# A change to a kernel

A Trainium2 kernel in Tile for eight cores. Each change is traced through the code before it is run; then its result is given, and at the end why.

## The inputs

From the reference program:

~~~python
D_MODEL = 1024
BATCH = 1
SEQ = 256
DEPTH = 2
GRID_W = 64
CTX_LEN = 256
M_HEADS = 4
M_HEAD_DIM = 128
M_WIDTH = M_HEADS * M_HEAD_DIM
M_CHUNK = 128
M_CONV = 5
MLA_HEADS = 8
MLA_Q_RANK = 256
MLA_KV_RANK = 128
MLA_NOPE = 64
MLA_ROPE = 32
MLA_V = 64
MLA_QK = MLA_NOPE + MLA_ROPE
G_HEADS = 8
G_KV_HEADS = 2
G_HEAD_DIM = 64
N_BRANCH = 3
BRANCH_W = 512
D_FF = 2816
Q_BLOCK = 128
ROPE_THETA = 10000.0
EPS = 1e-6
IN_SPLITS = (M_WIDTH, M_WIDTH, M_WIDTH, M_WIDTH, 4 * M_HEADS,
             MLA_Q_RANK, MLA_KV_RANK, MLA_ROPE,
             G_HEADS * G_HEAD_DIM, G_KV_HEADS * G_HEAD_DIM, G_KV_HEADS * G_HEAD_DIM,
             N_BRANCH * D_MODEL)
D_IN = sum(IN_SPLITS)
kernel_name = 'hybrid_mlstm_mla_gqa_prefix_block'
_drawn_inputs = setup_float32
def setup_float32(seed: int = 0) -> dict:
    key = jax.random.key(0)
    ks = jax.random.split(key, 24)
    f32 = jnp.float32
    D = D_MODEL
    def nrm(k, shape, scale):
        return jax.random.normal(k, shape, f32) * scale
    def gain(k, shape):
        return 1.0 + 0.02 * jax.random.normal(k, shape, f32)
    gk = jax.random.split(ks[8], 4)
    b_mgate = jnp.stack([
        nrm(gk[0], (DEPTH, M_HEADS), 0.1),
        jax.random.uniform(gk[1], (DEPTH, M_HEADS), f32, 3.0, 6.0),
        nrm(gk[2], (DEPTH, M_HEADS), 0.1),
        jax.random.uniform(gk[3], (DEPTH, M_HEADS), f32, 3.0, 6.0),
    ], axis=1)
    return {
        'x': nrm(ks[0], (BATCH, SEQ, D), 1.0),
        'c': nrm(ks[1], (BATCH, D), 1.0),
        'ctx': nrm(ks[2], (BATCH, CTX_LEN, D), 1.0),
        'c_ctx': nrm(ks[3], (D,), 1.0),
        'w_mod': nrm(ks[4], (DEPTH, D, 9 * D), 0.5 * D ** -0.5),
        'b_mod': nrm(ks[5], (DEPTH, 9 * D), 0.01),
        'g_norm': gain(ks[6], (DEPTH, 3, D)),
        'w_ffn_in': nrm(ks[7], (DEPTH, 2, D, 2 * D_FF), D ** -0.5),
        'w_ffn_out': nrm(ks[9], (DEPTH, 2, D_FF, D), D_FF ** -0.5),
        'w_in': nrm(ks[10], (DEPTH, D, D_IN), D ** -0.5),
        'b_mgate': b_mgate,
        'w_conv': nrm(ks[11], (DEPTH, M_CONV, 1, 2 * M_WIDTH), M_CONV ** -0.5),
        'g_mhead': gain(ks[12], (DEPTH, M_WIDTH)),
        'g_cq': gain(ks[13], (DEPTH, MLA_Q_RANK)),
        'g_ckv': gain(ks[14], (DEPTH, MLA_KV_RANK)),
        'w_uq': nrm(ks[15], (DEPTH, MLA_Q_RANK, MLA_HEADS * MLA_QK), MLA_Q_RANK ** -0.5),
        'w_ukv': nrm(ks[16], (DEPTH, MLA_KV_RANK, MLA_HEADS * (MLA_NOPE + MLA_V)), MLA_KV_RANK ** -0.5),
        'g_q_mla': gain(ks[17], (DEPTH, MLA_QK)),
        'g_k_mla': gain(ks[18], (DEPTH, MLA_QK)),
        'g_q_gqa': gain(ks[19], (DEPTH, G_HEAD_DIM)),
        'g_k_gqa': gain(ks[20], (DEPTH, G_HEAD_DIM)),
        'w_branch': nrm(ks[21], (DEPTH, N_BRANCH, BRANCH_W, D), BRANCH_W ** -0.5),
        'w_out': nrm(ks[22], (DEPTH, D, D), D ** -0.5),
    }
def setup_float32(seed=0):
    import zlib
    import numpy as np
    out = dict(_drawn_inputs(seed))
    spreads = {}
    factors = {'b_mod': 5.123,
     'g_norm': 8.0,
     'g_mhead': 44.571,
     'g_cq': 8.0,
     'g_ckv': 8.0,
     'g_q_mla': 8.0,
     'g_k_mla': 8.0,
     'g_q_gqa': 8.0,
     'g_k_gqa': 8.0}
    for name, (base, spread) in spreads.items():
        noise = np.random.default_rng([zlib.crc32(name.encode()), seed]).standard_normal(out[name].shape)
        drawn = base * np.exp(spread * noise) if base else spread * noise
        out[name] = __import__('jax').numpy.asarray(drawn.astype(out[name].dtype))
    for name, factor in factors.items():
        out[name] = (out[name] * factor).astype(out[name].dtype)
    return out
def setup_inputs():
    return {k: jnp.asarray(v).astype(jnp.bfloat16) for k, v in setup_float32(0).items()}
~~~

## The kernel

This version passes the check below. Parts that the changes do not touch are left out, as marked.

~~~python
import numpy as np
import concourse.bass as bass
from concourse import mybir
AF = mybir.ActivationFunctionType
ALU = mybir.AluOpType
AX = mybir.AxisListType
BF = mybir.dt.bfloat16
H = mybir.dt.float16
F32 = mybir.dt.float32
I32 = mybir.dt.int32
GRP = [list(range(8))]
EPS = 1e-6
# ... lines 13 to 23 left out
def _tables():
# ... lines 25 to 29 left out
    def cs(inv):
        ang = np.concatenate([rows * inv, cols * inv], axis=-1)
        c, s = np.cos(ang), np.sin(ang)
        C = np.concatenate([c, c], -1)
        S = np.concatenate([-s, s], -1)
        return [a.reshape(2, 128, -1).transpose(1, 0, 2).reshape(128, -1) for a in (C, S)]
    i = np.arange(128)
    ident = np.eye(128)
    up = (i[:, None] <= i[None, :]).astype(np.float32)
    lo = (i[:, None] >= i[None, :]).astype(np.float32)
    gC, gS = cs(inv_g)
    mC, mS = cs(inv_m)
    const = np.concatenate([ident, up, lo, gC, gS, mC, mS], axis=1).astype(np.float32)
    mask = np.zeros((2, 128, 2, 2, 128), np.float32)
# ... lines 44 to 46 left out
            q = 128 * p + i[None, :]
            mask[p, :, 0, j, :] = s <= q
            mask[p, :, 1, j, :] = s >= q
# ... lines 50 to 56 stand in the diff
        cst = es.enter_context(tc.sbuf_pool(name="cst", bufs=1))
        wm = es.enter_context(tc.sbuf_pool(name="wm", bufs=1))
        wf = es.enter_context(tc.sbuf_pool(name="wf", bufs=2))
        wi = es.enter_context(tc.sbuf_pool(name="wi", bufs=1))
# ... lines 61 to 70 left out
        class tmp:
            @staticmethod
            def tile(shape, dt, name):
                n = int(np.prod(shape[1:])) * mybir.dt.size(dt)
                for lim, pool, tag in pools:
                    if n <= lim:
                        return pool.tile(shape, dt, name=name, tag=tag or name)
                raise ValueError(name)
        psA = es.enter_context(tc.psum_pool(name="psA", bufs=6))
        psS = es.enter_context(tc.psum_pool(name="psS", bufs=2))
        def PA(shape, dt=F32):
            return psA.tile(shape, dt, name="pa", tag="pa")
        def PB(shape, dt=F32):
            return psA.tile(shape, dt, name="pa", tag="pa")
        def PS(shape, dt=F32):
            return psS.tile(shape, dt, name="pss", tag="pss")
        last = {}
        def TT(out, a, b, op):
            last["V"] = V.tensor_tensor(out, a, b, op)
        def STT(out, a, s, b, op0, op1):
            last["V"] = V.scalar_tensor_tensor(out, a, s, b, op0, op1)
        def TS(out, a, s1, s2, op0, op1=None):
            if op1 is None:
# ... lines 94 to 109 stand in the diff
                (s,) = cc.sems
                inc = cc.remote_dma_broadcast_einops(dst, src, remote_sem=s, **kw)
                cc.wait_inc(s, inc, acquire=[dst])
        def allgather(dst, src, stream):
            bcast(dst, src, stream, repeat="R p f -> S p R f")
        def gather_tok(dst, src, stream):
            bcast(dst[:].rearrange("p k (r t) -> p k r t", r=8), src[:], stream, repeat="R p k t -> S p k R t")
        def alltoall(dst, src, stream):
            bcast(dst, src, stream, rearrange="R p S f -> S p R f")
        def rsqrt(v, shape, nm):
            y = tmp.tile(shape, F32, name="rq_y" + nm)
            G.tensor_tensor(y[:], v, nhalf[0 : shape[0], 0 : shape[1]], ALU.pow)
# ... lines 122 to 125 left out
        def load(out, in_, depth=None):
# ... lines 127 to 129 left out
            if depth:
                fly = 0
                for e, m in reversed(bulk):
                    fly += m
                    if fly > depth:
                        tc.add_manual_dep(i.ins, e, mybir.DependencyInfo(DC.Sync, DR.DATA), reason="paced load")
# ... lines 136 to 152 left out
        SP.dma_start(out=cv[:, 0, :], in_=ins["c_ctx"][:].rearrange("(p k) -> p k", k=8))
        A.dma_start(out=cv[:, 1, :], in_=ins["c"][0, :].rearrange("(p k) -> p k", k=8))
# ... lines 155 to 161 left out
        A.dma_start(out=tab[:, 0:128], in_=tab_d[:, 0:128])
        A.dma_start(out=xt[0][:], in_=ins["ctx"][0])
        SP.dma_start(out=xt[1][:], in_=ins["x"][0])
        prow = cst.tile([48, 128], BF, name="prow")
        SP.dma_start(out=prow[:], in_=ins["g_norm"][:].rearrange("l n (t c) -> (l n t) c", c=128))
        brow = cst.tile([72, 2, 128], BF, name="brow")
        SP.dma_start(out=brow[:], in_=ins["b_mod"][:].rearrange("l (t c) -> t l c", c=128))
# ... lines 169 to 186 left out
        gC = tab[:, 384:512].rearrange("p (t d) -> p t d", t=2)
        gS = tab[:, 512:640].rearrange("p (t d) -> p t d", t=2)
        mC = tab[:, 640:704].rearrange("p (t d) -> p t d", t=2)
        mS = tab[:, 704:768].rearrange("p (t d) -> p t d", t=2)
        idb = cst.tile([128, 128], BF, name="idb")
        V.tensor_copy(idb[:], ident)
        idh = cst.tile([128, 128], H, name="idh")
# ... lines 194 to 233 left out
        mods = {}
# ... lines 235 to 243 left out
        def finish_mods(l, j0, j1, view):
            n = j1 - j0
            full = cst.tile([128, n, 8, 2], F32, name="mf%d_%d" % (l, j0))
            TT(
                full[:].rearrange("p j t s -> p (j t) s"),
                view,
                bT[:, l, 8 * j0 : 8 * j1].unsqueeze(2).to_broadcast([128, n * 8, 2]),
                ALU.add,
            )
            for j in range(j0, j1):
                v = full[:, j - j0]
                if j % 3 == 1:
                    o = cst.tile([128, 8, 2], F32, name="mA%d_%d" % (l, j))
                    gn = par[:, (l * 3 + j // 3) * 8 : (l * 3 + j // 3) * 8 + 8].unsqueeze(2).to_broadcast([128, 8, 2])
                    STT(o[:], v, 1.0, gn, ALU.add, ALU.mult)
                    mods[l, j] = o[:]
                elif j % 3 == 2:
                    o = cst.tile([128, 8, 2], F32, name="mG%d_%d" % (l, j))
                    TS(o[:], v, 0.5 if j == 5 else 8.0, None, ALU.mult)
                    mods[l, j] = o[:]
                else:
                    mods[l, j] = v
        d01 = mod_mm(lambda k, i: wm01[:, k, 128 * i : 128 * i + 128], 2, "a")
        finish_mods(0, 0, 2, d01[:].rearrange("p r (i s) -> p (r i) s", s=2))
        def small_params():
            load(tab[:, 128:NT], tab_d[:, 128:NT])
            prow2 = cst.tile([26, 128], BF, name="prow2")
# ... lines 271 to 277 left out
            gm_q = cst.tile([128, 2, 2, 96], BF, name="gmq")
            gg_q = cst.tile([128, 2, 2, 64], BF, name="ggq")
# ... lines 280 to 284 left out
            bgr = cst.tile([128, 2, 4, 4], BF, name="bgr")
            load(bgr[:], ins["b_mgate"][:].unsqueeze(0).to_broadcast([128, 2, 4, 4]))
            maskf = tmp.tile([128, 512], F32, name="maskf")
            load(maskf[:], mask_d[bass.ds(pid % 2, 1), :, :].rearrange("o p f -> p (o f)"))
            return prow2, gm_q, gg_q, gmh, bgr, maskf
        def small_compute(prow2, bgr, maskf):
            bg = cst.tile([128, 2, 4], F32, name="bg")
            V.tensor_copy(bg[:].rearrange("p l (g o) -> p (l g) o", o=1), bgr[:].rearrange("p l g h -> p (l g) h")[:, :, bass.ds(h_v, 1)])
            maskb = cst.tile([128, 2, 2, 128], H, name="maskb")
            V.tensor_copy(maskb[:].rearrange("p a b c -> p (a b c)"), maskf[:])
            pt2 = PS([128, 26], BF)
            PE.transpose(pt2[:], prow2[:], idb[0:26, 0:26])
            par2 = cst.tile([128, 26], F32, name="par2")
            V.tensor_copy(par2[:], pt2[:])
            return bg, maskb, par2
        def load_mixer(l):
            W = {}
            wqk = wi.tile([128, 8, 2, 128], BF, name="wqk")
# ... lines 303 to 335 left out
        def prep_mixer(l, W):
            V.tensor_copy(
                W["wt"][:, :, 192:196].unsqueeze(3),
                W["wg16"][:].rearrange("p k (g h) -> p k g h", g=4)[:, :, :, bass.ds(h_v, 1)],
            )
            for qk in range(2):
                for j in range(5):
                    c = 6 + 10 * qk + 5 * l + j
                    TS(W["dg"][:, qk, j, :], idb[:], par2[:, c : c + 1], None, ALU.mult)
        SN = ("c", "l")
        def tok_rsqrt(ps, n, nm):
            v = tmp.tile([32, n], F32, name="nv" + nm)
            TS(v[:], ps, EPS, None, ALU.add)
            r = rsqrt(v[:], [32, n], nm)
            return r
        def tok_bcast(r, n):
            pb = PS([128, n, 32])
            for i in range(n):
                mm(pb[:, i, :], r[:, i : i + 1].to_broadcast([32, 128]), ident[0:32, 0:32], True, True)
            return pb
        def norm_gen(s, Aj, Bj, out, key):
            xs = x[s]
            sq = tmp.tile([128, 8, 32], BF, name="sq")
# ... lines 359 to 370 stand in the diff
            h = act.tile([128, 8, 32], H, name="h" + SN[s])
            TT(h[:], t[:], Bj[:, :, s : s + 1].to_broadcast([128, 8, 32]), ALU.add)
# ... lines 373 to 383 stand in the diff
            t = tmp.tile([128, 8, 32], F32, name="ru")
            TT(t[:], ps[:], mods[gate][:, :, s : s + 1].to_broadcast([128, 8, 32]), ALU.mult)
            TT(x[s][:], x[s][:], t[:], ALU.add)
            if nxt:
                yield from norm_gen(s, mods[nxt[0], nxt[1] + 1], mods[nxt[0], nxt[1]], out, key)
        def out_proj(s, lhs, n_k, rhs, out, key, act_evac):
            src = act.tile([128, 8, 8, 32], H, name="osrc")
            for d2 in range(4):
# ... lines 392 to 395 left out
                o = src[:, :, 2 * d2 : 2 * d2 + 2, :].rearrange("p r e t -> p e r t")
                i = ps[:].rearrange("p e (r t) -> p e r t", r=8)
                if d2 in act_evac:
                    A.copy(o, i)
                else:
                    V.tensor_copy(o, i)
# ... lines 402 to 408 stand in the diff
            u = act.tile([128, 3, 256], H, name="u")
            for m in range(3):
                M = 128 if m < 2 else 96
                ps = PA([128, 2, 256])
                for ab in range(2):
                    for k in range(8):
                        mm(
                            ps[0:M, ab, :],
                            w1[:, k, ab, 128 * m : 128 * m + M],
                            hall[:, k, :],
                            k == 0,
                            k == 7,
                        )
                    if ab == 0:
# ... lines 423 to 432 stand in the diff
            yield from out_proj(s, lhs, 3, lambda k: u[0 : (128 if k < 2 else 96), k, :], out, key, (0, 1, 3))
        def latents_gen(l, s, hs, W, lat):
            h = hs[s][0]
            ps = PS([128, 4, 32])
            for m in range(4):
                M = 128 if m < 3 else 32
                for k in range(8):
                    mm(ps[0:M, m, :], W["wl"][:, k, 128 * m : 128 * m + M], h[:, k, :], k == 0, k == 7)
            sq = tmp.tile([128, 3, 32], BF, name="lsq")
            A.activation(sq[:, 0:2], ps[:, 0:2, :], AF.Square, scale=1.0 / 16)
            A.activation(sq[:, 2], ps[:, 2, :], AF.Square, scale=128 ** -0.5)
            lr = tmp.tile([128, 3, 32], F32, name="lr")
            A.copy(lr[:], ps[:, 0:3, :])
# ... lines 446 to 458 stand in the diff
                STT(lt[:, m, :], lr[:, m, :], par2[:, c : c + 1], r[:, 0 if m < 2 else 1, :], ALU.mult, ALU.mult)
# ... lines 460 to 466 stand in the diff
            V.memset(zp[:, :, 0:2], 0.0)
            V.memset(zp[:, :, 258:260], 0.0)
            ps = PA([128, 2, 256])
            qks = (1, 0) if queries else (1,)
            lo = 0 if queries else 1
            for qk in qks:
# ... lines 473 to 485 stand in the diff
            if queries:
                qT = act1.tile([128, 128], H, name="qT" + SN[s])
# ... lines 488 to 494 stand in the diff
            gt = act1.tile([128, 2, 4], F32, name="gt" + SN[s])
            V.memset(v1[:, :, 128:129], CQ)
            xn = act.tile([128, 2, 2, 64], F32, name="gxn")
            sq = tmp.tile([128, 2, 2, 64], F32, name="gsq")
            pts = []
            R[s].update(v1=v1, gv=gv, gt=gt)
            for t in range(2):
                pt_ = PA([128, 324])
                for k in range(8):
                    mm(pt_[:], hs[s][1][:, k, 128 * t : 128 * t + 128], W["wt"][:, k, :], k == 0, k == 7)
                A.activation(sq[:, t], pt_[:, 196:324].rearrange("p (a d) -> p a d", a=2), AF.Square, scale=0.125)
                TT(gt[:, t, :], pt_[:, 192:196], bg[:, l, :], ALU.add)
                A.activation(v1[:, t, 0:128], pt_[:, 0:128], AF.Copy, scale=CQ)
                V.tensor_copy(gv[:, t, :], pt_[:, 128:192])
# ... lines 509 to 524 stand in the diff
                for a in range(2):
                    STT(dst[:, t, a, :], pts[t][:, d * a : d * a + d], r[:, 2 * t + a : 2 * t + a + 1], gain[:, a, :], ALU.mult, ALU.mult)
            n = d - o
            if s == 1:
                hf = n // 2
# ... lines 530 to 539 stand in the diff
            return xb
        def qk_T(s, xb, d, nm, queries):
            ps = PB([128, 2, 256], H)
            lo = 0 if queries else 1
            for a in range(lo, 2):
                for t in range(2):
                    tr(ps[0:d, a, 128 * t : 128 * t + 128], xb[:, t, a, :], idh[:])
            qkT = act1.tile([128, 2, 256], H, name=nm + "qkT" + SN[s])
            A.copy(qkT[0:d, lo:2], ps[0:d, lo:2])
            return qkT[0:d, 0, :], qkT[0:d, 1, :]
        def mla_gen(l, s, lat, W, queries, R):
            lall = lat[s]
            xn = act.tile([128, 2, 2, 96], F32, name="mxn")
            sq = tmp.tile([128, 2, 2, 96], F32, name="msq")
            mv = act1.tile([128, 2, 64], H, name="mv" + SN[s])
            pts = []
            for t in range(2):
                ps = PB([128, 256])
                def L(c, n=128):
                    return lall[0:n, c, 128 * t : 128 * t + 128]
                mm(ps[:, 0:96], L(0), W["wuq"][:, 0, :], True, False)
                mm(ps[:, 0:96], L(1), W["wuq"][:, 1, :], False, True)
                mm(ps[:, 96:160], L(2), W["wukv"][:, 0:64], True, True)
                mm(ps[:, 160:192], L(3, 32), idh[0:32, 0:32], True, True)
                mm(ps[:, 192:256], L(2), W["wukv"][:, 64:128], True, True)
# ... lines 565 to 575 stand in the diff
            scale = 64 ** -0.5 if hd == "g" else 96 ** -0.5
            nk = 256 * len(st)
            nj = nk // 128
            pT = act.tile([128, 4, 256], H, name="pT")
            pes = []
            for t in range(2):
                ps = PB([128, 512])
                for i, ks in enumerate(st):
                    mm(ps[:, 256 * i : 256 * i + 256], q[:, 128 * t : 128 * t + 128], R[ks][hd + "k"], True, True)
                mx = tmp.tile([128, 1], F32, name="amx")
                V.reduce_max(mx[:], ps[:, 0:nk], AX.X)
                nm = tmp.tile([128, 1], F32, name="anm")
                TS(nm[:], mx[:], -scale, None, ALU.mult)
# ... lines 589 to 607 stand in the diff
                mm(po[lo : lo + 64, :], R[st[j // 2]][hd + "v"][:, j % 2, :], pT[:, j, :], j == 0, j == nj - 1)
# ... lines 609 to 615 stand in the diff
            f = tmp.tile([128, 2, 2], F32, name="mg_f")
            fv = gt[:].rearrange("p t (d g) -> p g d t", g=2)
            ab = tmp.tile([128, 2, 2], F32, name="mg_ab")
            A.activation(ab[:], fv[:, 1], AF.Abs)
            ex = tmp.tile([128, 2, 2], F32, name="mg_ex")
# ... lines 621 to 626 stand in the diff
                V.memset(pre[:], 0.0)
            else:
                V.tensor_copy(pre[:], prev["ftot"][:].unsqueeze(2).to_broadcast([128, 2, 2]))
            TT(pre[:, 0, 1:2], pre[:, 0, 1:2], f[:, 0, 0:1], ALU.add)
# ... lines 631 to 637 stand in the diff
                mm(pb[:, d, :], onesf[:], pre[:, d, :], False, True)
            bb = act1.tile([128, 2, 2], F32, name="bb" + SN[s])
# ... lines 640 to 652 stand in the diff
            i1 = 0.0 if prev is None else prev["M"][:, 1, 0:1]
# ... lines 654 to 660 stand in the diff
            g = gs[s]
            nk = 2 * len(st)
            qT = R[s]["qT"]
            pm = PS([128, 2])
            mo = tmp.tile([1, 2, 128], F32, name="ml_mo")
            V.tensor_copy(mo[:], g["M"][0:1, :, own])
# ... lines 667 to 669 left out
            TT(mc[:].unsqueeze(2), pm[:].unsqueeze(2), g["b"][:, :, bass.ds(p_v, 1)], ALU.add)
            mn = tmp.tile([128, 2], F32, name="ml_mn")
            TS(mn[:], mc[:], -1.0, 80.0, ALU.mult, ALU.min)
            em = tmp.tile([128, 2], F32, name="ml_em")
            A.activation(em[:], mn[:], AF.Exp)
            pS = PB([128, 4, 128])
# ... lines 676 to 682 stand in the diff
                    for t in range(2):
                        e, w = (G, own_g) if d == 1 and t == 1 else (V, own)
                        e.tensor_scalar(
                            D[:, 2 * i + t, :], g["M"][:, d, w], gs[ks]["c"][:, d, t : t + 1], 0.0, ALU.subtract, ALU.max
# ... lines 687 to 692 stand in the diff
                ATs.append(AT)
            yield S()
            po = PS([128, 128])
            for k in range(8):
# ... lines 697 to 707 stand in the diff
                pn = PS([128, 129])
                for j in range(nk):
                    mm(pn[:], AT[:, j, :], R[st[j // 2]]["v1"][:, j % 2, :], j == 0, j == nk - 1)
                dn = tmp.tile([128, 1], F32, name="ml_dn")
                TS(dn[:], pn[:, 128:129], -1.0, em[:, d : d + 1], ALU.mult, ALU.max)
                TT(dn[:], dn[:], pn[:, 128:129], ALU.max)
                rc = tmp.tile([128, 1], F32, name="ml_rc")
                V.reciprocal(rc[:], dn[:])
# ... lines 716 to 722 stand in the diff
            hh = hd[1]
# ... lines 724 to 740 stand in the diff
                for k in range(8):
                    mm(pg_[:], W["wgt"][:, k, n, :], hs[s][1][:, k, :], k == 0, k == 7)
# ... lines 743 to 749 stand in the diff
                pp = PA([128, 256])
                if n == 0:
                    for hh in range(4):
                        mm(pp[:].rearrange("p (r t) -> p r t", r=2), W["wbm"][:, hh, :], ys[s][1][:, 2 * hh : 2 * hh + 2, :], hh == 0, hh == 3)
                else:
                    lo = 0 if n == 1 else 64
                    for r in range(8):
                        mm(pp[:], W["wbag"][lo : lo + 64, r, :], ys[s][2][lo : lo + 64, r, :], r == 0, r == 7)
                pr = tmp.tile([128, 256], F32, name="mpr%d" % n)
                STT(pr[:], gth[s, n][:], 1.0, pp[:], ALU.add, ALU.mult)
                if acc is None:
                    acc = pr
                else:
# ... lines 763 to 769 stand in the diff
            for _ in g:
# ... lines 771 to 803 stand in the diff
        def when(a):
# ... lines 805 to 826 stand in the diff
        HS = [{} for _ in range(6)]
        SRC = [{} for _ in range(6)]
        R = [{0: {}, 1: {}} for _ in range(2)]
        LAT, GS, GTH, YS = ([{}, {}] for _ in range(4))
        W, P = {}, {}
        def add_mixer(l, st):
            E = lambda *k: ["%s%d%d" % (n, l, s) for n, s in k]
            for s in range(2):
                q = l == 0 or s == 1
                pr, pq = 1 - s, s
                h = ["hall%d%d" % (st, s), "prep%d" % l]
                add(3 + pq, lambda s=s: latents_gen(l, s, HS[st], W[l], LAT[l]), ["own%d%d" % (st, s), "prep%d" % l])
                add(4 + pq, lambda s=s, q=q: tm_gen(l, s, HS[st], W[l], q, R[l]), h)
                add(6 + pq, lambda s=s, q=q: qk_gen(l, s, HS[st], W[l], q, R[l]), h)
                add(1 + pq, lambda s=s: mg_gen(l, s, R[l], GS[l]), E(("gt", s)) + (E(("K", 0)) if s else []), high=True)
                add(2 + pq, lambda s=s, q=q: mla_gen(l, s, LAT[l], W[l], q, R[l]), ["lall%d%d" % (l, s)])
                if q:
                    src_ = act1.tile([128, 384], H, name="ys" + SN[s])
                    ym = xch.tile([128, 8, 128], H, name="ym" + SN[s])
                    yag = xch.tile([128, 8, 256], H, name="yag" + SN[s])
                    YS[l][s] = (src_, ym, yag)
                    ss = range(s + 1)
                    add(30 + pr, lambda s=s: gate_gen(l, s, HS[st], W[l], GTH[l]), h)
                    add(8 + pr, lambda s=s: ml_gen(l, s, R[l], GS[l], HS[st], W[l], YS[l]), E(*[(n, i) for i in ss for n in ("K", "Q", "gt")]), high=True)
                    add(10 + pr, lambda s=s: att_gen(l, s, "g", R[l], YS[l]), E(*[("g", i) for i in ss]))
                    add(10 + pr, lambda s=s: att_gen(l, s, "m", R[l], YS[l]), E(*[("m", i) for i in ss]) + E(("dg", s)))
                    add(1 + pr, lambda s=s: merge_gen(l, s, W[l], YS[l], GTH[l], SRC[st], "%d%d" % (st, s)), E(("G", s), ("yg", s)))
        def add_ffn(st, w, s):
            add(20, lambda: ffn_gen(s, HS[st], w, SRC[st], "%d%d" % (st, s)), ["hall%d%d" % (st, s)])
# ... lines 856 to 865 stand in the diff
                ev["hall0%d" % s] = 25.8 + 2.8 * s
            prow2, gm_q, gg_q, gmh, bgr, maskf = small_params()
            W[0] = load_mixer(0)
            pace[0] = 1
            w1w2[0, 1] = load_ffn(0, 1)
            add(1, lambda: mod_gen(lambda k, i: wm28[:, k, 128 * i : 128 * i + 128], 7, "b", 0, 2, 9), at=31.0)
            for s in range(2):
# ... lines 873 to 882 stand in the diff
                for kh in range(8):
                    load(
                        wm1[:, kh : kh + 1, :],
                        ins["w_mod"][1, :, bass.ds(pid * 1152, 1152)].rearrange("(p k) c -> p k c", k=8)[:, kh : kh + 1, :],
# ... lines 887 to 890 left out
            add(35, lambda: load_gen(load_wm1), ["G00"])
            add(19, lambda: mod_gen(lambda k, i: wm1[:, k, 128 * i : 128 * i + 128], 9, "c", 1, 0, 9), ["src11"])
# ... lines 893 to 896 left out
                add_ffn(3, (1, 0), s)
                add_trans(3, s, (1, 2), (1, 3))
# ... lines 899 to 907 stand in the diff
            add_trans(4, 1, (1, 5), (1, 6))
            add_ffn(5, (1, 1), 1)
# ... lines 910 to 914 left out
        for k in range(8):
            PE.transpose(pso[:, k, :], xo[:, k, :], idb[:])
# ... lines 917 to 920 left out
        SP.dma_start(out=outs[0][0].rearrange("(r i) d -> i r d", i=32), in_=fin[:])
~~~

## The check

Each version is built for the chip and then run in the instruction-level simulator with its race detector on. The run must end, and the outputs must be finite and agree with the reference within bounds. A version can fail by a data race, a semaphore race, a deadlock, NaN or inf, wrong values, a read of memory that it has not written, or a refusal by the build. The simulator fills memory that was never written with NaN and refuses most reads of bytes that still belong to an earlier tile. Tile gives a tile its slot at its first write; tiles of one tag take their slots in the order in which the code first writes them, while other ready work may be reordered; a deadlock over slots is found when the kernel is built.

## Change 1, to the kernel above

~~~diff
--- before.py
+++ after.py
@@ -50,7 +50,53 @@
     return const, mask.reshape(2, 128, 512)
 def kernel(tc, ins, outs):
     nc = tc.nc
-    V, A, G, PE, SP = nc.vector, nc.scalar, nc.gpsimd, nc.tensor, nc.sync
+    PE, SP = nc.tensor, nc.sync
+    clk = dict(PE=25.8, V=25.8, A=25.8, G=25.8, t=25.8, last="PE", start=25.8, table="e")
+    SWITCH = {AF.Ln: "l", AF.Exp: "e", AF.Tanh: "e"}
+    def spend(e, cost):
+        if e == "PE":
+            s = max(clk["PE"], clk["start"])
+        else:
+            s = max(clk[e], clk["t"] + (0.2 if clk["last"] != e else 0.08))
+        clk[e] = s + cost
+        clk["t"] = max(clk["t"], clk[e]) if e == "PE" else clk[e]
+        clk["last"] = e
+    def size(ap):
+        return int(np.prod(ap.shape[1:]))
+    def half(*aps):
+        return all(mybir.dt.size(x.dtype) == 2 and "PSUM" not in str(type(x.tensor)) for x in aps if hasattr(x, "dtype"))
+    class Engine:
+        def __init__(self, eng, name):
+            self.eng, self.name = eng, name
+        def __getattr__(self, op):
+            f = getattr(self.eng, op)
+            if op in ("dma_start", "partition_id", "remote_dma_broadcast_einops"):
+                return f
+            def call(*a, **k):
+                r = f(*a, **k)
+                n = max(size(x) for x in a[:2] if hasattr(x, "shape"))
+                if self.name == "V":
+                    if op == "memset":
+                        c = 0.01
+                    elif op == "tensor_tensor_scan":
+                        c = 0.0025 * n
+                    else:
+                        c = 0.065 + n * (0.0004 if half(*a[:2]) else 0.00104)
+                elif self.name == "A":
+                    c = 0.05 + n * 0.00083
+                    if op == "activation":
+                        want = SWITCH.get(a[2])
+                        if want and want != clk["table"]:
+                            clk["table"] = want
+                            c += 1.28
+                else:
+                    c = 0.05 + n * (0.0053 if op == "tensor_scalar" else 0.0021)
+                    if len(a) > 3 and a[3] == ALU.pow:
+                        c = 0.33 + 0.164 * n
+                spend(self.name, c)
+                return r
+            return call
+    V, A, G = Engine(nc.vector, "V"), Engine(nc.scalar, "A"), Engine(nc.gpsimd, "G")
     from contextlib import ExitStack
     es = ExitStack()
     with es:
@@ -94,16 +140,15 @@
                 V.tensor_scalar(out, a, s1, None, op0)
             else:
                 V.tensor_scalar(out, a, s1, s2, op0, op1)
-        clk = dict(pe=25.8, cost=0.0)
         ev = {}
         def mm(out, l, r, start, stop):
-            n = int(np.prod(r.shape[1:])) * 0.00047 * (4 if r.dtype == F32 else 1)
-            clk["cost"] += max(0.03, n)
+            n = size(r) * 0.00051 * (4 if r.dtype == F32 else 1)
+            spend("PE", max(0.027, n))
             PE.matmul(out, l, r, start=start, stop=stop)
         def S(lat=0.0, needs=(), **sets):
             return lat, needs, sets
         def tr(out, i, ident_):
-            clk["cost"] += 0.06
+            spend("PE", 0.107)
             PE.transpose(out, i, ident_)
         def bcast(dst, src, stream, **kw):
             with tc.collective(replica_groups=GRP, shared_outs=[dst], sems=1, stream=stream) as cc:
@@ -359,12 +404,12 @@
             A.activation(sq[:], xs[:], AF.Square, scale=1.0 / 32)
             xa = tmp.tile([128, 8, 32], F32, name="xa")
             G.tensor_tensor(xa[:], xs[:], Aj[:, :, s : s + 1].to_broadcast([128, 8, 32]), ALU.mult)
-            yield S(1.6)
+            yield S(0.1)
             ps = PS([32, 1])
             for k in range(8):
                 mm(ps[:], sq[:, k, :], onb[:, 0:1], k == 0, k == 7)
             r = tok_rsqrt(ps[:], 1, "n")
-            yield S(1.5)
+            yield S(0.1)
             pb = tok_bcast(r, 1)
             t = tmp.tile([128, 8, 32], F32, name="nt")
             TT(t[:], xa[:], pb[:].to_broadcast([128, 8, 32]), ALU.mult)
@@ -373,11 +418,11 @@
             hall = xch.tile([128, 8, 256], H, name="hall" + SN[s])
             gather_tok(hall, h, SN[s])
             out[s] = (h, hall)
-            yield S(**{"own" + key: 1.0, "hall" + key: 3.6})
+            yield S(**{"own" + key: 0.0, "hall" + key: 2.9})
         def trans_gen(s, src, gate, nxt, out, key):
             dst = xch.tile([128, 8, 256], H, name="rs" + SN[s], tag="yag" + SN[s])
             alltoall(dst[:], src[s][:], SN[s])
-            yield S(2.6, needs=["mods%d" % gate[0]] + (["mods%d" % nxt[0]] if nxt else []))
+            yield S(2.9, needs=["mods%d" % gate[0]] + (["mods%d" % nxt[0]] if nxt else []))
             ps = PS([128, 8, 32])
             for r in range(8):
                 mm(ps[:].rearrange("p k t -> p (k t)"), idh[:], dst[:, r, :], r == 0, r == 7)
@@ -402,7 +447,7 @@
                 if d2 < 3:
                     yield S()
             out[s] = src[:].rearrange("p r k t -> p r (k t)")
-            yield S(**{"src" + key: 0.7})
+            yield S(**{"src" + key: 0.0})
         def ffn_gen(s, h, w, out, key):
             hall = h[s][1]
             w1, w2 = w1w2[w]
@@ -423,10 +468,11 @@
                         yield S()
                 th = tmp.tile([128, 256], F32, name="fth")
                 A.activation(th[0:M], ps[0:M, 0, :], AF.Tanh, scale=0.5)
+                yield S()
                 t1 = tmp.tile([128, 256], F32, name="ft1")
                 STT(t1[0:M], th[0:M], 1.0, ps[0:M, 0, :], ALU.add, ALU.mult)
                 STT(u[0:M, m, :], t1[0:M], 1.0 / 32, ps[0:M, 1, :], ALU.mult, ALU.mult)
-                yield S(1.1 if m == 2 else 0.0)
+                yield S()
             def lhs(k, d):
                 M = 128 if k < 2 else 96
                 return w2[0:M, k, 128 * d : 128 * d + 128]
@@ -446,13 +492,13 @@
             lt = act1.tile([128, 4, 32], H, name="lt" + SN[s])
             G.memset(lt[:, 3, :], 0.0)
             V.tensor_copy(lt[0:32, 3, :], ps[0:32, 3, :])
-            yield S(0.9)
+            yield S(0.1)
             p2 = PS([32, 2])
             mm(p2[:, 0:1], sq[:, 0, :], onb[:, 0:1], True, False)
             mm(p2[:, 0:1], sq[:, 1, :], onb[:, 0:1], False, True)
             mm(p2[:, 1:2], sq[:, 2, :], onb[:, 0:1], True, True)
             rt = tok_rsqrt(p2[:], 2, "l")
-            yield S(1.5)
+            yield S(0.1)
             r = tok_bcast(rt, 2)
             for m in range(3):
                 c = 2 * l + m if m < 2 else 4 + l
@@ -460,7 +506,7 @@
             lall = xch.tile([128, 4, 256], H, name="lall" + SN[s])
             gather_tok(lall, lt, SN[s])
             lat[s] = lall
-            yield S(**{"lall%d%d" % (l, s): 3.4})
+            yield S(**{"lall%d%d" % (l, s): 2.3})
         CQ = 0.25 * 128 ** -0.5
         def qk_gen(l, s, hs, W, queries, R):
             zp = act.tile([128, 2, 260], H, name="zp")
@@ -473,13 +519,14 @@
                 for k in range(8):
                     mm(ps[:, qk, :], W["wqk"][:, k, qk, :], hs[s][1][:, k, :], k == 0, k == 7)
             A.copy(zp[:, lo:2, 2:258], ps[:, lo:2, :])
-            yield S(0.9)
+            yield S(0.1)
             pc = PA([128, 2, 256])
             for qk in qks:
                 for j in range(5):
                     mm(pc[:, qk, :], W["dg"][:, qk, j, :], zp[:, qk, j : j + 256], j == 0, j == 4)
             th = tmp.tile([128, 2, 256], F32, name="cth")
             A.activation(th[:, lo:2, :], pc[:, lo:2, :], AF.Tanh, scale=0.5)
+            yield S(0.1)
             kT = act1.tile([128, 256], H, name="kT" + SN[s])
             STT(kT[:], th[:, 1, :], 1.0, pc[:, 1, :], ALU.add, ALU.mult)
             R[s]["kT"] = kT
@@ -488,7 +535,7 @@
                 own = bass.ds(p_v * 128, 128)
                 STT(qT[:], th[:, 0, own], 1.0, pc[:, 0, own], ALU.add, ALU.mult)
                 R[s]["qT"] = qT
-            yield S(**{"Q%d%d" % (l, s): 1.4})
+            yield S(**{"Q%d%d" % (l, s): 0.0})
         def tm_gen(l, s, hs, W, queries, R):
             v1 = act1.tile([128, 2, 129], H, name="v1" + SN[s])
             gv = act1.tile([128, 2, 64], H, name="gv" + SN[s])
@@ -509,16 +556,17 @@
                 pts.append(pt_[:, 196:324])
                 if t == 0:
                     yield S()
-            xb = qk_norm(s, pts, sq, xn, gg_q[:, l], 64, 0, gC, gS, "g")
-            yield S(3.5 + 1.5 * s, **{"gt%d%d" % (l, s): 0.8})
+            xb = yield from qk_norm(s, pts, sq, xn, gg_q[:, l], 64, 0, gC, gS, "g")
+            yield S(0.1, **{"gt%d%d" % (l, s): 0.0})
             R[s]["gq"], R[s]["gk"] = qk_T(s, xb, 64, "g", queries)
-            yield S(**{"g%d%d" % (l, s): 0.9})
-        def qk_norm(s, pts, sq, xn, gain, d, o, C, S, nm):
+            yield S(**{"g%d%d" % (l, s): 0.0})
+        def qk_norm(s, pts, sq, xn, gain, d, o, Ct, St, nm):
             vs = tmp.tile([128, 4], F32, name="gvs" + nm)
             V.tensor_reduce(vs[:], sq[:].rearrange("p t a d -> p (t a) d"), AX.X, ALU.add)
             v = tmp.tile([128, 4], F32, name="gvv" + nm)
             TS(v[:], vs[:], EPS, None, ALU.add)
             r = rsqrt(v[:], [128, 4], nm)
+            yield S(0.1)
             xb = act.tile([128, 2, 2, d], H, name=nm + "xb")
             dst = xb if s == 0 else xn
             for t in range(2):
@@ -530,10 +578,10 @@
                 t1 = tmp.tile([128, 2, 2, n], F32, name=nm + "r1")
                 t2 = tmp.tile([128, 2, 2, n], F32, name=nm + "r2")
                 for t in range(2):
-                    Cb = C[:, t, :].unsqueeze(1).to_broadcast([128, 2, n])
+                    Cb = Ct[:, t, :].unsqueeze(1).to_broadcast([128, 2, n])
                     TT(t1[:, t], xn[:, t, :, o:d], Cb, ALU.mult)
-                    TT(t2[:, t, :, 0:hf], xn[:, t, :, o + hf : d], S[:, t, 0:hf].unsqueeze(1).to_broadcast([128, 2, hf]), ALU.mult)
-                    TT(t2[:, t, :, hf:n], xn[:, t, :, o : o + hf], S[:, t, hf:n].unsqueeze(1).to_broadcast([128, 2, hf]), ALU.mult)
+                    TT(t2[:, t, :, 0:hf], xn[:, t, :, o + hf : d], St[:, t, 0:hf].unsqueeze(1).to_broadcast([128, 2, hf]), ALU.mult)
+                    TT(t2[:, t, :, hf:n], xn[:, t, :, o : o + hf], St[:, t, hf:n].unsqueeze(1).to_broadcast([128, 2, hf]), ALU.mult)
                 TT(xb[:, :, :, o:d], t1[:], t2[:], ALU.add)
                 if o:
                     A.copy(xb[:, :, :, 0:o], xn[:, :, :, 0:o])
@@ -565,11 +613,11 @@
                 A.activation(sq[:, t], ps[:, 0:192].rearrange("p (a d) -> p a d", a=2), AF.Square, scale=96 ** -0.5)
                 A.copy(mv[:, t, :], ps[:, 192:256])
                 pts.append(ps)
-            xb = qk_norm(s, pts, sq, xn, gm_q[:, l], 96, 64, mC, mS, "m")
+            xb = yield from qk_norm(s, pts, sq, xn, gm_q[:, l], 96, 64, mC, mS, "m")
             R[s]["mv"] = mv
-            yield S(4.0 + 1.5 * s)
+            yield S(0.1)
             R[s]["mq"], R[s]["mk"] = qk_T(s, xb, 96, "m", queries)
-            yield S(**{"m%d%d" % (l, s): 0.9})
+            yield S(**{"m%d%d" % (l, s): 0.0})
         def att_gen(l, s, hd, R, ys):
             st = [0] if s == 0 else [0, 1]
             q = R[s][hd + "q"]
@@ -589,19 +637,20 @@
                 pe = att.tile([128, 512], H, name="ape")
                 sm = tmp.tile([128, 1], F32, name="asm")
                 A.activation(pe[:, 0:nk], ps[:, 0:nk], AF.Exp, bias=nm[:], scale=scale, accum_out=sm[:])
+                yield S(0.1)
                 rc = tmp.tile([128, 1], F32, name="arc")
                 V.reciprocal(rc[:], sm[:])
                 di = att.tile([128, 128], H, name="adi")
                 TS(di[:], idh[:], rc[:], None, ALU.mult)
                 pes.append((pe, di))
-                yield S(2.4 * t)
+                yield S(0.1)
             for t in range(2):
                 pe, di = pes[t]
                 pp = PB([128, 4, 128])
                 for j in range(nj):
                     mm(pp[:, j, :], pe[:, 128 * j : 128 * j + 128], di[:], True, True)
                 A.copy(pT[:, 0:nj, 128 * t : 128 * t + 128], pp[:, 0:nj, :])
-                yield S(0.8 * t)
+                yield S(0.1)
             lo = 64 if hd == "g" else 0
             po = PS([128, 256])
             for j in range(nj):
@@ -609,7 +658,7 @@
             yo, yag = ys[s][0][lo : lo + 64, 128:384], ys[s][2][lo : lo + 64]
             A.copy(yo, po[lo : lo + 64, :])
             allgather(yag, yo, SN[s])
-            yield S(**{"y%s%d%d" % (hd, l, s): 2.8, "d%s%d%d" % (hd, l, s): 0.0})
+            yield S(**{"y%s%d%d" % (hd, l, s): 2.3, "d%s%d%d" % (hd, l, s): 0.0})
         def mg_gen(l, s, R, gs):
             gt = R[s]["gt"]
             prev = gs.get(s - 1)
@@ -621,6 +670,7 @@
             A.activation(ex[:], ab[:], AF.Exp, scale=-1.0)
             ln = tmp.tile([128, 2, 2], F32, name="mg_ln")
             A.activation(ln[:], ex[:], AF.Ln, bias=onesf[:, 0:1])
+            yield S(0.1)
             STT(f[:], fv[:, 1], 0.0, ln[:], ALU.min, ALU.subtract)
             pre = tmp.tile([128, 2, 2], F32, name="mg_pre")
             if prev is None:
@@ -631,7 +681,7 @@
             TT(pre[:, 1, 0:1], pre[:, 1, 0:1], f[:, 1, 1:2], ALU.add)
             ftot = act1.tile([128, 2], F32, name="ftot" + SN[s])
             TT(ftot[:], f[:, :, 0], f[:, :, 1], ALU.add)
-            yield S(4.5)
+            yield S(0.1)
             pb = PS([128, 2, 2])
             for d in range(2):
                 mm(pb[:, d, :], upT if d == 0 else loT, f[:, d, :], True, False)
@@ -640,13 +690,14 @@
             V.tensor_copy(bb[:], pb[:])
             cc = act1.tile([128, 2, 2], F32, name="cc" + SN[s])
             TT(cc[:], fv[:, 0], bb[:], ALU.subtract)
-            yield S(0.7)
+            yield S(0.1)
             pr = PB([128, 2, 256])
             for d in range(2):
                 for t in range(2):
                     mm(pr[:, d, 128 * t : 128 * t + 128], cc[:, d, t : t + 1].to_broadcast([128, 128]), ident, True, True)
             cr = tmp.tile([128, 2, 256], F32, name="mg_cr")
             A.copy(cr[:], pr[:])
+            yield S(0.1)
             M = xch.tile([128, 2, 256], F32, name="mM" + SN[s])
             i0 = 0.0 if prev is None else prev["M"][:, 0, 255:256]
             V.tensor_tensor_scan(M[:, 0, :], cr[:, 0, :], cr[:, 0, :], i0, ALU.max, ALU.max)
@@ -654,7 +705,7 @@
             rv = cr[:, 1, ::-1]
             V.tensor_tensor_scan(M[:, 1, ::-1], rv, rv, i1, ALU.max, ALU.max)
             gs[s] = dict(M=M, c=cc, b=bb, ftot=ftot)
-            yield S(**{"K%d%d" % (l, s): 2.2})
+            yield S(**{"K%d%d" % (l, s): 0.0})
         def ml_gen(l, s, R, gs, hs, W, ys):
             own, own_g, own_p = bass.ds(p_v * 128, 128), bass.ds(p_g * 128, 128), bass.ds(p_p * 128, 128)
             st = [0] if s == 0 else [0, 1]
@@ -676,7 +727,7 @@
             for i, ks in enumerate(st):
                 for t in range(2):
                     mm(pS[:, 2 * i + t, :], R[ks]["kT"][:, 128 * t : 128 * t + 128], qT[:], True, True)
-            ATs = []
+            ATs, Es = [], []
             for d in range(2):
                 D = tmp.tile([128, 4, 128], F32, name="ml_D")
                 for i, ks in enumerate(st):
@@ -687,6 +738,10 @@
                         )
                 E = tmp.tile([128, 4, 128], H, name="ml_E")
                 A.activation(E[:, 0:nk], D[:, 0:nk], AF.Exp, scale=-1.0)
+                Es.append(E)
+            yield S(0.1)
+            for d in range(2):
+                E = Es[d]
                 TT(E[:, nk - 2 : nk], E[:, nk - 2 : nk], maskb[:, d], ALU.mult)
                 AT = att.tile([128, 4, 128], BF, name="ml_A")
                 TT(AT[:, 0:nk], E[:, 0:nk], pS[:, 0:nk], ALU.mult)
@@ -697,11 +752,12 @@
                 mm(po[:], hs[s][1][:, k, own_p], W["wo"][:, k, :], k == 0, k == 7)
             to = tmp.tile([128, 128], F32, name="ml_to")
             A.activation(to[:], po[:], AF.Tanh, scale=0.5)
+            yield S(0.1)
             sg = tmp.tile([128, 128], F32, name="ml_sg")
             TS(sg[:], to[:], 0.5, 0.5, ALU.mult, ALU.add)
             gg = act.tile([128, 128], F32, name="ml_gg")
             TT(gg[:], sg[:], gmh[:, l, :], ALU.mult)
-            yield S(2.0 + s)
+            yield S(0.1)
             hd = []
             for d in range(2):
                 AT = ATs[d]
@@ -716,7 +772,7 @@
                 hh = tmp.tile([128, 128], F32, name="ml_h%d" % d)
                 if d == 0:
                     TS(hh[:], pn[:, 0:128], rc[:], None, ALU.mult)
-                    yield S(1.0)
+                    yield S(0.1)
                 else:
                     STT(hh[:], pn[:, 0:128], rc[:], hd[0][:], ALU.mult, ALU.add)
                 hd.append(hh)
@@ -724,17 +780,19 @@
             sq = tmp.tile([128, 128], F32, name="ml_sq")
             vs = tmp.tile([128, 1], F32, name="ml_vs")
             A.activation(sq[:], hh[:], AF.Square, scale=128 ** -0.5, accum_out=vs[:])
+            yield S(0.1)
             v = tmp.tile([128, 1], F32, name="ml_v")
             TS(v[:], vs[:], EPS, None, ALU.add)
             r = rsqrt(v[:], [128, 1], "h")
+            yield S(0.1)
             y = tmp.tile([128, 128], H, name="ml_y")
             STT(y[:], hh[:], r, gg[:], ALU.mult, ALU.mult)
-            yield S(3.0)
+            yield S(0.1)
             pt_ = PS([128, 128], H)
             tr(pt_[:], y[:], idh[:])
             V.tensor_copy(ys[s][0][:, 0:128], pt_[:])
             allgather(ys[s][1][:], ys[s][0][:, 0:128], SN[s])
-            yield S(**{"yM%d%d" % (l, s): 2.8})
+            yield S(**{"yM%d%d" % (l, s): 2.3})
         def gate_gen(l, s, hs, W, gth):
             for n in range(3):
                 pg_ = PA([128, 256])
@@ -743,7 +801,7 @@
                 th = xch.tile([128, 256], F32, name="gth%d" % n + SN[s])
                 A.activation(th[:], pg_[:], AF.Tanh, scale=0.5)
                 gth[s, n] = th
-                yield S(**({"G%d%d" % (l, s): 0.5} if n == 2 else {}))
+                yield S(**({"G%d%d" % (l, s): 0.0} if n == 2 else {}))
         def merge_gen(l, s, W, ys, gth, src, key):
             acc = None
             for n in (2, 1, 0):
@@ -763,7 +821,7 @@
                     nx = act.tile([128, 256], H, name="mT") if n == 0 else tmp.tile([128, 256], F32, name="mt01")
                     TT(nx[:], acc[:], pr[:], ALU.add)
                     acc = nx
-                yield S(1.0 if n == 0 else 0.0, needs={2: ["ym%d%d" % (l, s)], 1: ["yM%d%d" % (l, s)], 0: []}[n])
+                yield S(needs={2: ["ym%d%d" % (l, s)], 1: ["yM%d%d" % (l, s)], 0: []}[n])
             mT = acc
             yield from out_proj(s, lambda k, d: W["wout"][:, 128 * d : 128 * d + 128], 1, lambda k: mT[:], src, key, (0, 2))
         def run(g):
@@ -771,33 +829,22 @@
                 pass
         active = []
         def add(prio, g, needs=(), at=0.0, high=False, after=False):
-            active.append(dict(prio=prio, f=g, g=None, needs=list(needs), ready=at, high=high, after=after))
-        warm = [False]
-        wtile = None
-        def keep_warm(n):
-            for _ in range(n):
-                PE.matmul(wtile[:], idh[:], wsrc[:], start=True, stop=True)
+            active.append(dict(prio=prio, f=g, g=None, needs=list(needs), ready=at))
         def step(a):
             from contextlib import nullcontext
-            start = max(clk["pe"], when(a))
-            idle = start - clk["pe"]
-            if idle > 0.6 and warm[0]:
-                keep_warm(int(0.7 * min(idle, 4.0) / 0.22))
-            clk["cost"] = 0.0
+            start = max(clk["PE"], when(a))
+            clk["start"] = clk["t"] = when(a)
+            clk["last"] = "PE"
             if a["g"] is None:
                 a["g"] = a["f"]()
                 if a["prio"] == 20:
                     a["prio"] = 19
-            with tc.high_priority() if a["high"] else nullcontext():
-                with tc.issue_after(last["V"].ins) if a["after"] else nullcontext():
-                    try:
-                        lat, needs, sets = next(a["g"])
-                    except StopIteration:
-                        active.remove(a)
-                        return
-            end = start + clk["cost"]
-            if clk["cost"]:
-                clk["pe"] = end
+            try:
+                lat, needs, sets = next(a["g"])
+            except StopIteration:
+                active.remove(a)
+                return
+            end = clk["t"]
             a["ready"], a["needs"] = end + lat, list(needs)
             for k, d in sets.items():
                 ev[k] = end + d
@@ -805,22 +852,23 @@
             if any(n not in ev for n in a["needs"]):
                 return None
             return max([a["ready"]] + [ev[n] for n in a["needs"]])
+        def pick(c):
+            return (max(when(c), clk["PE"]), c["prio"])
         def drive():
             while active:
-                c = [(max(when(a), clk["pe"]), a["prio"], i) for i, a in enumerate(active) if when(a) is not None]
+                c = [pick(a) + (i,) for i, a in enumerate(active) if when(a) is not None]
                 assert c, [(a["needs"], a["prio"]) for a in active]
                 step(active[min(c)[2]])
         def until(k):
             while not all(n in ev for n in k):
-                c = [(max(when(a), clk["pe"]), a["prio"], i) for i, a in enumerate(active) if when(a) is not None]
+                c = [pick(a) + (i,) for i, a in enumerate(active) if when(a) is not None]
                 assert c, [(a["needs"], a["prio"]) for a in active]
                 step(active[min(c)[2]])
         def mod_gen(wt, n, nm, l, j0, j1):
             d = mod_mm(wt, n, nm)
-            yield S(4.5)
-            with tc.issue_after(last["V"].ins):
-                finish_mods(l, j0, j1, d[:].rearrange("p r (i s) -> p (r i) s", s=2))
-            yield S(**{"mods%d" % l: 0.5})
+            yield S(2.5)
+            finish_mods(l, j0, j1, d[:].rearrange("p r (i s) -> p (r i) s", s=2))
+            yield S(**{"mods%d" % l: 0.0})
         def load_gen(f):
             f()
             yield S()
@@ -856,10 +904,7 @@
         def add_trans(st, s, gate, nxt):
             k = "%d%d" % (st, s)
             add(0, lambda: trans_gen(s, SRC[st], gate, nxt, HS[st + 1] if nxt else None, "%d%d" % (st + 1, s)), ["src" + k], high=True)
-        wsrc = cst.tile([128, 512], H, name="wsrc")
-        V.memset(wsrc[:], 0.0)
-        warm[0] = False
-        PEO = tc.manual_schedule(engines={mybir.EngineType.PE})
+        PEO = tc.manual_schedule(engines={mybir.EngineType.PE, mybir.EngineType.DVE, mybir.EngineType.Activation})
         with PEO:
             for s in range(2):
                 run(norm_gen(s, mods[0, 1], mods[0, 0], HS[0], "0%d" % s))
@@ -873,10 +918,9 @@
                 add_ffn(0, (0, 0), s)
                 add_trans(0, s, (0, 2), (0, 3))
             until(["src01"])
-            with tc.issue_after(last["V"].ins):
-                bg, maskb, par2 = small_compute(prow2, bgr, maskf)
-                prep_mixer(0, W[0])
-            ev["prep0"] = clk["pe"]
+            bg, maskb, par2 = small_compute(prow2, bgr, maskf)
+            prep_mixer(0, W[0])
+            ev["prep0"] = clk["PE"]
             add_mixer(0, 1)
             wm1 = wm.tile([128, 8, 1152], BF, name="wmb2", tag="wmb")
             def load_wm1():
@@ -899,9 +943,8 @@
             until(["src10", "src11"])
             W[1] = load_mixer(1)
             until(["src30", "hall31"])
-            with tc.issue_after(last["V"].ins):
-                prep_mixer(1, W[1])
-            ev["prep1"] = clk["pe"]
+            prep_mixer(1, W[1])
+            ev["prep1"] = clk["PE"]
             add_mixer(1, 4)
             until(["src31"])
             w1w2[1, 1] = load_ffn(1, 1)
~~~

### Trace

1. Hunks in order.
 - Head: V, A and G become `Engine` wrappers that forward the call, then price it into `clk`.
 - `mm`/`tr` call `spend`; the old `clk` is removed.
 - norm, trans, out_proj: latencies and event delays only.
 - ffn: a yield between `fth` and its readers; PSUM tag "pa" is held over it.
 - latents, qk: latencies; `pc` and `cth` are held over a new yield.
 - tm, mla, qk_norm: `yield from`; parameters renamed `Ct`, `St`; two "pa" tiles are held over a yield.
 - att: a yield after Exp (`sm`, `pe` held).
 - mg: yields after Ln and after the `cr` copy.
 - ml: `Es` holds two `ml_E` tiles; more yields (`pS`, `to`, `vs`, `r` held).
 - gate, merge: event delays only.
 - Driver: `keep_warm`, `high_priority` and `issue_after` removed; `pick` added; `wsrc` dropped; `manual_schedule` extends to DVE and Activation.

2. Wrapper. `r = f(*a, **k)` forwards every argument and returns the instruction, so `last["V"] = V.tensor_tensor(...)` still holds it. `n = max(size(x) for x in a[:2] if hasattr(x, "shape"))` would raise on an empty sequence. Every printed call passes its output first and positionally: `A.copy(o, i)`, `V.memset(zp..., 0.0)`, `G.memset(lt[:, 3, :], 0.0)`, `e.tensor_scalar(D...)`. DMA starts, which use keywords, return early with `return f`. `A.activation(..., AF.Square, scale=...)` has `a[2]`. For pow, `len(a) > 3 and a[3] == ALU.pow` matches `G.tensor_tensor(y, v, nhalf, ALU.pow)`. Some setup calls are left out. No printed call raises.

3. Does a local name hide the new `S`? The old `qk_norm(..., C, S, nm)` would have made `yield S(0.1)` call a table. The renaming to `St` and the three rewritten rope lines remove that. `ml_gen` uses `pS`, `E`, `D`, none of them `S`. `mg_gen` has `M`, `f`, `pr`. Closed by `def qk_norm(s, pts, sq, xn, gain, d, o, Ct, St, nm)`.

4. qk_norm is now a generator. Both callers use `xb = yield from qk_norm(...)`, and `return xb` supplies the value. No other printed caller exists.

5. Removed names. `clk["pe"]` became `clk["PE"]` in `step`, in `pick` (now used by `drive` and `until`) and in both `ev["prep..."]` lines. `wsrc` and `wtile` were read only by `keep_warm`, which has gone. `add` still accepts `high=` and `after=`.

6. ml arithmetic. Trip d=0: D from `c[:, 0]`, E0 = Exp(-D), appended. Trip d=1: likewise E1. After the yield, `E = Es[d]` gets `maskb[:, d]` and `pS`, and AT goes to `ATs`. Pairing by d holds; values match the old loop.

7. Are handoffs written before use? `kT` and `qT` are placed in R before the "Q" event. `gs[s]` is set before "K". `R[s]["gq"]` is set before "g". `mv` and `mq` come before "m". "gt" is raised after `gt` is filled and `R[s].update` has run. Merge needs "G". No generator starts on a missing key. Zero event delays change only the emission order; data waits still come from access history, so no race follows from them.

8. Can the lowered latencies make mod_gen "c" read `wm1` before `load_wm1` is emitted? The loader needs "G00" with prio 35; the reader needs "src11" with prio 19. `src11` comes after stage-1 attention, ml and merge of s=1, whose chains leave the modelled PE unclaimed, and a ready loader has key `(clk["PE"], 35)`, which beats anything with a later `when`. Starvation over that whole span is improbable, though not excluded by a line.

9. PSUM "pss", two slots. In norm, `ps` is consumed by `tok_rsqrt` before the yield. In latents, `ps` is copied before its yield and `p2` is consumed before its yield. In mg, `pb` has its last read in `V.tensor_copy(bb[:], pb[:])`, before the yield. In ml, `po` is read by Tanh before the yield, and `pn` is finished before `S(0.1)`. In out_proj, the lines that allocate and fill `ps` are left out. No printed "pss" tile newly crosses a yield.

10. PSUM "pa", six slots, one bank each: `[128, 2, 256]` F32 is 2048 bytes, and 6+2 banks are all eight. Newly held: tm two, mla two, qk `pc` one, ml `pS` one, ffn `ps` one (already held after ab=0). A closed ring needs a seventh first write in program order while six have their last readers later. With tm0 (2), mla0 (2), qk0 (1) and ffn (1) all held, six are live, and one more PA would block PE ahead of the reader.

11. How long is a hold? In tm, pow on `[128, 4]` is priced at 0.33 + 0.164*4 = 0.99 us, plus a few DVE steps, so about 2 us. One tm trip is 8 x 324 x 0.00051 = 1.3 us of PE. Hence one or two other steps fit in a hold, and a ready tm (prio 4 or 5) beats qk, ffn and gate at the same clock. Two or three holders, four or five banks, is the likely peak; six is at the edge. Exact concurrency depends on `hall` times and cannot be formed here.

12. SBUF tags. `Es` needs two `ml_E` (1024 bytes each) at once. Were that tag to hold one slot, E1's Exp on the ordered ACT queue would wait for E0's mask product on DVE. DVE may meanwhile run another generator needing a later ACT result: a cycle. The `pools` table is in left-out lines, so its slot counts are unknown. The same holds for `fth`, `cth` and `asm`. `xa` and `lr` were already held across yields.

13. Manual order on DVE and ACT. Program order is a topological order of the data, and PE already followed it, so data waits alone cannot cycle; only slots can. The collectives are emitted before their readers, and the printed emission branches on no core index.

14. Weighing. No operand, shape, value or event is broken by a printed line. The riskiest new access is the E1 write while E0 is live, together with the two "pa" tiles held through qk_norm; the short modelled holds of step 11 speak for the banks, while the slot count behind `ml_E` is unseen. Forecast: it should pass, with a slot deadlock found at build as the main alternative.

Verdict before the run: it passes the check (chance of passing: 64 in 100).

### Result

The version deadlocked.

~~~text
concourse.bass_interp.DeadlockException: Deadlock detected!
Tile wqk_1774 (needed by I-1787, InstDMACopy from kernel.py::172) is waiting for a slot of tag 'wqk' (without tag= or offset=, a tile's tag is its name) of pool 'wi' (bufs=1); all of that tag's slots are held by wqk_325.
Tile pa_1035 (needed by I-1036, InstMatmult from kernel.py::147) is waiting for a slot of tag 'pa' (without tag= or offset=, a tile's tag is its name) of pool 'psA' (bufs=6); all of that tag's slots are held by pa_1011, pa_1027, pa_898, pa_965, pa_973, pa_987.
If the tiles on a line above must be live at the same time, raise bufs= for their tag or give some of them another tag.
Core 0, ins I-1037, InstMatmult from kernel.py::147 deadlocked waiting for instruction I-1036, InstMatmult from kernel.py::147 to start in instruction I-1037
Core 0, ins I-1038, InstMatmult from kernel.py::147 deadlocked waiting for instruction I-1037, InstMatmult from kernel.py::147 to start in instruction I-1038
Core 0, ins I-1041, InstActivation from kernel.py::76 deadlocked waiting for instruction I-1037, InstMatmult from kernel.py::147 to complete in instruction I-1041
Core 0, ins I-1041, InstActivation from kernel.py::76 deadlocked waiting for instruction I-1039, InstMatmult from kernel.py::147 to complete in instruction I-1041
Core 0, ins I-1041, InstActivation from kernel.py::76 deadlocked waiting for instruction I-1038, InstMatmult from /opt
~~~

## Trying a fix

Step 10 found this ring. `I-1036` needs seventh `pa_1035`; `pa_898`, `pa_965`, `pa_973`, `pa_987`, `pa_1011` and `pa_1027` hold tag `pa` (bufs=6). The `yield S(0.1)` in `qk_norm` parks two banks per generator, for mla and tm alike. Removing it suffices; the message is cut.

~~~diff
--- before.py
+++ after.py
@@ -557,5 +557,5 @@
                 if t == 0:
                     yield S()
-            xb = yield from qk_norm(s, pts, sq, xn, gg_q[:, l], 64, 0, gC, gS, "g")
+            xb = qk_norm(s, pts, sq, xn, gg_q[:, l], 64, 0, gC, gS, "g")
             yield S(0.1, **{"gt%d%d" % (l, s): 0.0})
             R[s]["gq"], R[s]["gk"] = qk_T(s, xb, 64, "g", queries)
@@ -567,5 +567,4 @@
             TS(v[:], vs[:], EPS, None, ALU.add)
             r = rsqrt(v[:], [128, 4], nm)
-            yield S(0.1)
             xb = act.tile([128, 2, 2, d], H, name=nm + "xb")
             dst = xb if s == 0 else xn
@@ -614,5 +613,5 @@
                 A.copy(mv[:, t, :], ps[:, 192:256])
                 pts.append(ps)
-            xb = yield from qk_norm(s, pts, sq, xn, gm_q[:, l], 96, 64, mC, mS, "m")
+            xb = qk_norm(s, pts, sq, xn, gm_q[:, l], 96, 64, mC, mS, "m")
             R[s]["mv"] = mv
             yield S(0.1)
~~~

For each `s`, at most `tm_gen`'s first tile and one `pc` now cross a yield together; `pS` comes only after both, and an FFN holds one. Two streams thus park four banks, and `mla_gen` adds two within its step: six of six. No new buffer is used. The remaining risk is an SBUF slot deadlock that this one hid, such as two live `ml_E` tiles, since the slot counts stand in left-out lines. Chance of passing: 70 in 100.

The patched version passed the check.

The pass confirms that without `qk_norm`'s parking the tag's six slots suffice on this schedule; the patched version was not run on a chip. The patch cures the fault. It gives up one yield among many: no other generator's instructions can now be emitted between the pow and the products that read its result. The yield before `qk_T` stays, so other generators' matmuls can still be emitted while the pow runs. The six-of-six count assumes that the left-out `mod_mm` parks no `pa` tile. No other printed place needs mending.

## Why change 1 failed

Slots of one tag are first written in code order, and under `manual_schedule` a first write that finds every slot held blocks its engine if that engine is listed. If the readers that free a slot are emitted later on ordered engines and can run only after that write, the wait closes into a cycle; each parked tile's last reader is a DVE instruction, and the change ordered DVE too. Before it, only ffn's first yield and tm's `t == 0` yield visibly parked a tile.

On a chip. The build stops while the instructions are being ordered, so no program exists and nothing reaches a chip.

The trace in hindsight. Step 10 found the mechanism, then counted tm0, mla0, qk0 and ffn only. The s=1 generators, ml's `pS` and the two tiles that one mla step takes at once were not added.

Step 11 went wrong: "Two or three holders, four or five banks, is the likely peak". It priced competing steps by tm's 1.3 us. An mla step has two trips of about 0.19 us, so about 0.38 us for two tiles, well inside the 0.99 us pow. Modelled time was treated as a bound, though `pick` compares only time and priority, and `add_mixer` queues tm, mla and qk for both s. That was printed.

Step 14's "short modelled holds" repeats this. Step 13 rightly left slots as the only cycle.

Step 12 raised `ml_E`; the message names no such tag, and the patched version passes with both `Es` tiles kept. The message's `wqk` line is a consequence: that load waits for the last use of `wqk_325`, which the blocked engines do not reach, and the patch leaves that tag alone. Step 9's "pss" finding is not contradicted. Step 1's "gate, merge: event delays only" is inexact, since merge also loses its 1.0 us latency at `n == 0`; that did not decide the result.

To carry over. When yields are added between a PSUM tile's write and its last read, and engine order is fixed by emission, sum the tiles that all concurrently queued generators can park plus what the next step takes. If that sum stays within the tag's slots, the tag cannot close such a ring. A larger sum is not yet a deadlock: one follows when the order actually emitted brings a first write to a tag whose slots are all held by tiles whose last reads can run only after it. The placement of the yields or a check in the driver can rule that out; a rough estimate from modelled times does not.
